# A change to a kernel

A Trainium2 kernel in raw Bass. Each change is traced through the code before it is run; then its result is given, and at the end why.

## The inputs

From the reference program:

~~~python
D_MODEL = 2048
BATCH = 1
SEQ = 256
DEPTH = 1
MLA_HEADS = 16
MLA_Q_RANK = 512
MLA_KV_RANK = 512
MLA_NOPE = 128
MLA_ROPE = 64
MLA_V = 128
MLA_QK_DIM = MLA_NOPE + MLA_ROPE
ROPE_THETA = 10000.0
FOX_HEADS = 16
FOX_HEAD_DIM = 128
FOX_FORGET_BIAS = 2.0
MLA_WIDTH = MLA_HEADS * MLA_V
FOX_WIDTH = FOX_HEADS * FOX_HEAD_DIM
MIX_WIDTH = MLA_WIDTH + FOX_WIDTH
Q_BLOCK = 128
PEER_HEADS = 8
PEER_QUERY_DIM = 256
PEER_HALF = PEER_QUERY_DIM // 2
PEER_N_KEYS = 128
PEER_N_EXPERTS = PEER_N_KEYS * PEER_N_KEYS
PEER_TOPK = 16
PEER_BLOCK = 128
NORM_EPS = 1e-6
IN_SPLIT_SIZES = (MLA_Q_RANK, MLA_KV_RANK, MLA_ROPE,
                  FOX_WIDTH, FOX_WIDTH, FOX_WIDTH, FOX_HEADS,
                  MLA_WIDTH, FOX_WIDTH)
IN_WIDTH = sum(IN_SPLIT_SIZES)
IN_SPLIT_POINTS = tuple(sum(IN_SPLIT_SIZES[:i + 1]) for i in range(len(IN_SPLIT_SIZES) - 1))
DEPTH_2 = 2
D_MIX = D_MODEL
A_HEADS = 4
A_HEAD_DIM = 128
A_QK_HALF = A_HEAD_DIM // 2
D_A = A_HEADS * A_HEAD_DIM
def setup_inputs(seed=0):
    out = dict(first_inputs(seed))
    for name, value in second_inputs(seed + 1).items():
        if name != "x":
            out[name + "_2"] = value
    return out
def setup_inputs(seed=0):
    import zlib
    import numpy as np
    out = dict(_drawn_inputs(seed))
    spreads = {}
    factors = {'mix_norm_g': 3.51,
     'b_gate': 6.904,
     'mla_q_latent_g': 7.251,
     'mla_kv_latent_g': 6.288,
     'mla_q_norm_g': 7.778,
     'mla_k_norm_g': 7.678,
     'fox_q_norm_g': 5.106,
     'fox_k_norm_g': 5.751,
     'diff_lambda_2': 6.771,
     'diff_head_gain_2': 30.409,
     'conv_b_2': 8.0,
     'conv_ln_g_2': 31.742,
     'conv_ln_b_2': 28.775}
    for name, (base, spread) in spreads.items():
        noise = np.random.default_rng([zlib.crc32(name.encode()), seed]).standard_normal(out[name].shape)
        drawn = base * np.exp(spread * noise) if base else spread * noise
        out[name] = __import__('jax').numpy.asarray(drawn.astype(out[name].dtype))
    for name, factor in factors.items():
        out[name] = (out[name] * factor).astype(out[name].dtype)
    return out
~~~

## The kernel

This version passes the check below. Parts that the changes do not touch are left out, as marked.

~~~python
import math
from contextlib import ExitStack
import numpy as np
import concourse.bass as bass
from concourse import mybir
F32 = mybir.dt.float32
U32 = mybir.dt.uint32
I32 = mybir.dt.int32
ALU = mybir.AluOpType
ACT = mybir.ActivationFunctionType
AX = mybir.AxisListType.X
P = 128
S = 256
TT = S // P
D = 2048
# ... lines 16 to 20 left out
UNIT = 2048
# ... lines 22 to 28 left out
TAPS = 31
# ... lines 30 to 38 left out
for _name, _n in COLS:
    COL[_name] = NCOLS
# ... lines 41 to 45 left out
for _name, _n in KONST:
    KOL[_name] = NKONST
    NKONST += _n
GROUPS = ["fox", "mla"] * 4
KINDS2 = ["diff", "dil", "dil"]
EMIX = [[0, 0, 4, 5, 0], [10, 6, 6, 6, 0]]
# ... lines 52 to 57 stand in the diff
BUF = []
for _n in range(2 * TT * SLOTS):
    BUF.append(min(allowed(_n), key=lambda b: max([m for m in range(_n) if BUF[m] == b], default=b - NB - 1)))
PREV = [max([m for m in range(n) if BUF[m] == BUF[n]], default=None) for n in range(2 * TT * SLOTS)]
ARRIVALS = [BUF[:n + 1].count(BUF[n]) for n in range(2 * TT * SLOTS)]
def order1():
# ... lines 64 to 73 left out
    return o + [("fin", N1 - 1, d) for d in range(4)]
def order2():
# ... lines 76 to 79 left out
    return o + [("gate", 3, q) for q in range(4)] + [("pw", 0, 0)] + [("out", 2, q) for q in range(4)] + \
        [("fin", 3, d) for d in range(4)]
# ... lines 82 to 86 left out
def width(name):
    return {"small": 1280, "r": 1024}.get(name, UNIT)
PASSES = [("a", 0), ("e", 0), ("a", 1), ("e", 1), ("b", 0, 0), ("b", 1, 0), ("b", 0, 1), ("b", 1, 1)]
CH = {}
STREAM = []
_ended = {"proj": 0, "used": 0, "bank": 0}
# ... lines 93 to 104 stand in the diff
ARRIVE = []
_sent = [0] * RING
# ... lines 107 to 113 stand in the diff
    _u += FETCHES[-1][1]
def place(p, row):
    return divmod(row + ODD[("a", 1) if p[0] == "a" else ("b", p[1], 0)], 2)
def in_pairs(units, odd):
    o = np.zeros((len(units) // 2 + 1, 2, P, UNIT), units.dtype)
    o.reshape(-1, P, UNIT)[odd:odd + len(units)] = units
    return o.transpose(0, 2, 1, 3).reshape(-1, P, 2 * UNIT)
# ... lines 121 to 128 left out
    def link(self, ins):
        self.add(ins)
        self.own()
def build(nc, a, out):
    with ExitStack() as ctx:
        def sb(name, shape, dt=F32):
            return ctx.enter_context(nc.sbuf_tensor(name, shape, dt))
        def sem(name):
            return ctx.enter_context(nc.semaphore(name))
        def v3(ap, b):
            return ap.rearrange("p (a b) -> p a b", b=b)
# ... lines 140 to 143 left out
        x_sb = sb("x_sb", [P, TT, D])
        hT = sb("hT", [P, DC, P])
        hrow = sb("hrow", [P, TT, D])
        ring = sb("ring", [P, RING, UNIT])
        rows = sb("rows", [P, NB, D])
# ... lines 149 to 155 left out
        psO = ctx.enter_context(nc.psum_tensor("psO", [P, 4, 512], F32))
# ... lines 157 to 176 left out
        msum, nmean, ssl, rsl = take(4), take(2), take(4), take(2)
        part3, shift, vart = take(2), take(2), take(6)
# ... lines 179 to 194 left out
        def wk(lo, hi):
            return work[:, lo:hi]
        q192 = v3(wk(0, 768), 192)
        q_raw, k_raw, v1 = wk(0, 512), wk(1280, 1792), wk(1792, 2304)
        rr, kr = wk(768, 1024), wk(1024, 1280)
        qT, kT1 = v3(wk(2304, 2816), P), v3(wk(2816, 3328), P)
        qrT, krT1 = v3(wk(3328, 3584), P), v3(wk(3584, 3840), P)
        S0, PT = wk(3840, 4864), wk(4864, 5888)
        mN, mT, gate = wk(5888, 6400), v3(wk(6400, 6912), P), wk(6912, 7424)
        mT_raw = wk(6400, 6912)
        cqT, ckvT = v3(wk(7424, 7936), P), v3(wk(7936, 8448), P)
# ... lines 206 to 210 left out
        S1 = wk(7424, 8448)
        u_n, glu_n = S1[:, 0:512], S1[:, 512:1024]
        convh = v3(wk(8448, 9080), P + TAPS - 1)
        cacc, csq = v3(wk(9080, 9592), P), v3(wk(3328, 3840), P)
# ... lines 215 to 220 stand in the diff
        fvc, mvc = kv[:, 2048:4096], kv[:, 6144:8192]
        mkr = v3(kv[:, 8192:9216], P)
        akc = [v3(kv[:, 3072 * l:3072 * l + 512], P) for l in range(LAYERS2)]
# ... lines 224 to 234 left out
        skT = v3(wk(3840, 5888), NK)
# ... lines 236 to 240 left out
        names = ["unit_used", "proj_ready", "bank_done", "x_in", "x_left_in", "x1_in", "in_in", "first_in", "booted", "gain_done", "gain_taken", "chunk_taken", "act_own", "dve_own", "pool_own",
                 "k_in", "h_norm", "xt_done", "xt_act", "xt_dve", "rope_arg", "rope_sin", "lam_dot", "lam_exp", "lat_scaled", "latT_done",
                 "latq_ready", "latk_ready", "f_abs", "f_log", "logf_ready", "f_done", "f_ready", "rhsF_ready", "rs_ready", "qk_ready",
                 "qkT_done", "q_turned", "rT_done", "qT_ready", "kT_ready", "s_done", "shifted", "exp_done", "p_ready", "pT_done", "PT_ready",
                 "y_done", "ysq_ready", "yss_ready", "yrs_ready", "m_ready", "mT_done", "mT_ready", "x_added", "ssx_ready",
# ... lines 246 to 252 stand in the diff
         latq_ready, latk_ready, f_abs, f_log, logf_ready, f_done, f_ready, rhsF_ready, rs_ready, qk_ready,
         qkT_done, q_turned, rT_done, qT_ready, kT_ready, s_done, shifted, exp_done, p_ready, pT_done, PT_ready,
         y_done, ysq_ready, yss_ready, yrs_ready, m_ready, mT_done, mT_ready, x_added, ssx_ready,
# ... lines 256 to 262 stand in the diff
        block = ctx.enter_context(nc.Block())
        def nk(t):
            return P * (t + 1)
# ... lines 266 to 291 left out
        def _(dve):
# ... lines 293 to 295 left out
            seen = {"xt": 0, "qkT": 0, "rT": 0, "s": 0, "exp": 0, "y": 0, "rs": 0, "bank": 0, "sc": 0}
            peer = {"n": 0, "lo": 0, "hi": 0}
            def slot():
# ... lines 299 to 305 left out
                else:
# ... lines 307 to 310 left out
                    V.scalar_tensor_tensor(out=x_sb[:, t, :], in0=row_buf(n), scalar=dots[t][:, k:k + 1], in1=x_sb[:, t, :],
# ... lines 312 to 323 left out
            def take_xT(split, how, which=range(4)):
                for r in which:
                    seen["xt"] += 1
                    if not (split and r % 2):
                        continue
                    dve.wait_ge(xt_done, seen["xt"])
# ... lines 330 to 348 left out
            def startup():
# ... lines 350 to 374 left out
                link(V.tensor_reduce(lamv[:, 0:4], v3(dprod, 64), AX, ALU.add))
# ... lines 376 to 386 left out
            def softmax_in(kind, t, i, W, u):
                seen["s"] += 1
                dve.wait_ge(s_done, seen["s"])
# ... lines 390 to 409 left out
                link(V.tensor_reduce(negm[:, 4 * u:4 * u + 4], W4, AX, ALU.max, negate=True))
# ... lines 411 to 416 left out
            def take_kT(kind, t, i, l):
                seen["qkT"] += 1
                dve.wait_ge(qkT_done, seen["qkT"])
# ... lines 420 to 422 left out
            def take_y(gate_chunk):
                seen["y"] += 1
                dve.wait_ge(exp_done, seen["exp"])
                link(V.reciprocal(linv[:, 0:4], lsum[:, 0:4]))
                dve.wait_ge(chunk_taken, gate_chunk + 1)
                dve.wait_ge(y_done, seen["y"])
# ... lines 429 to 434 left out
            def add_out(t, alpha, between=None, step=0.02):
                for d in range(4):
                    if between is not None:
                        mix(between + step * d)
                    seen["bank"] += 1
                    dve.wait_ge(bank_done, seen["bank"])
                    xv = x_sb[:, t, 512 * d:512 * (d + 1)]
                    if alpha is None:
                        V.tensor_tensor(xv, xv, psO[:, d, :], ALU.add).then_inc(x_added, 1)
                        continue
                    sum_ = msum[:, d:d + 1]
                    if t == 1:
                        link(V.tensor_tensor_reduce(out=xv, in0=xv, in1=psO[:, d, :], scale=1.0, scalar=0.0, op0=ALU.add, op1=ALU.add,
                                                    accum_out=sum_))
                        dve.sem_inc(x_added, 1)
                    else:
                        if alpha == 0.0:
                            link(V.tensor_copy(xv, psO[:, d, :]))
                        else:
                            link(V.scalar_tensor_tensor(out=xv, in0=xv, scalar=alpha, in1=psO[:, d, :], op0=ALU.mult, op1=ALU.add))
                        dve.sem_inc(x_added, 1)
                        link(V.tensor_reduce(sum_, xv, AX, ALU.add))
                    if d == 2:
# ... lines 458 to 463 stand in the diff
                turn(v3(PT[:, 0:n], P), v3(S0[:, 0:n], P))
                dve.sem_inc(PT_ready, 1)
            def layer_stats(t, r):
                nm, sh, dev, bias = nmean[:, t:t + 1], shift[:, t:t + 1], vart[:, 1:2], vart[:, 0:1]
                link(V.tensor_scalar(nm, msum[:, 3:4], part3[:, t:t + 1], -1.0 / D, ALU.add, ALU.mult))
# ... lines 469 to 479 stand in the diff
                if t == 0:
                    V.memset(vart[:, 4:5], 1.0).then_inc(booted, 1)
                    dve.wait_ge(first_in, 16)
                take_xT(split, "mix_g")
# ... lines 484 to 499 left out
                for g in range(N1):
# ... lines 501 to 513 left out
                    else:
                        mix(at_y)
                        take_y(CH["a", t, "gate", g - 1])
                        if t == 0:
                            turn(mT, v3(mN, P))
# ... lines 519 to 522 left out
                    seen["rs"] += 1
                    dve.wait_ge(rs_ready, seen["rs"])
# ... lines 525 to 554 left out
                    else:
                        seen["rT"] += 1
                        dve.wait_ge(rT_done, seen["rT"])
# ... lines 558 to 560 left out
                    seen["exp"] += 1
                    if t == 0:
# ... lines 563 to 566 left out
                        if g == 0:
                            dve.wait_ge(bgrow_in, 16)
# ... lines 569 to 572 left out
                        dve.sem_inc(gate_biased, 1)
                    mix(1.0 if t == 0 or g < N1 - 1 else 0.84)
                take_y(CH["a", t, "gate", N1 - 1])
                add_out(t, None, 0.88 if t else None, 0.04)
# ... lines 577 to 590 left out
            def experts(t, split):
# ... lines 592 to 597 left out
                take_xT(split, "ffn_g", (0, 1))
# ... lines 599 to 601 left out
                link(V.tensor_reduce(ssum[:, t:t + 1], ssx, AX, ALU.add))
                dve.sem_inc(ssum_ready, 1)
                take_xT(split, "ffn_g", (2, 3))
# ... lines 605 to 609 left out
                for d in range(4):
# ... lines 611 to 613 left out
                    own.add(V.scalar_tensor_tensor(out=hrow[:, t, w], in0=x_sb[:, t, w], scalar=rsh[:, t:t + 1],
                                                   in1=psO[:, d, :] if t else grow[:, w], op0=ALU.mult, op1=ALU.mult))
# ... lines 616 to 620 left out
                for i in range(4):
                    stage(EMIX[t][1 + i])
                    seen["sc"] += 1
                    dve.wait_ge(sc_done, seen["sc"])
                    link(V.tensor_copy(sc, v3(psO[:, i, :], NK)))
# ... lines 626 to 637 left out
                    for c, (op, amount) in enumerate(((ALU.logical_shift_right, 4), (ALU.bitwise_and, 15))):
# ... lines 639 to 642 left out
                        link(V.tensor_reduce((p0, p1)[c], v3(eq, TOPK), AX, ALU.add))
# ... lines 644 to 653 left out
            def weigh(t):
                tv = v3(gates[t], TOPK)
                dve.wait_ge(top_exp, t + 1)
                link(V.tensor_reduce(tks[:, 0:8], tv, AX, ALU.add))
# ... lines 658 to 668 left out
            def apply_ln(t):
                if t == 0:
                    dve.wait_ge(lnrow_in, 64)
                for d in range(4):
                    w = slice(512 * d, 512 * (d + 1))
                    own.add(V.scalar_tensor_tensor(out=hrow[:, 1, w], in0=x_sb[:, t, w], scalar=nmean[:, t:t + 1], in1=ln_g[:, w],
                                                   op0=ALU.add, op1=ALU.mult))
                    if t == 1 and d == 0:
                        layer_rs(1, 4)
                    own.own()
                    V.scalar_tensor_tensor(out=x_sb[:, t, w], in0=hrow[:, 1, w], scalar=rsl[:, t:t + 1], in1=ln_b[:, w],
                                           op0=ALU.mult, op1=ALU.add).then_inc(x_norm, 1)
# ... lines 681 to 700 stand in the diff
                if r == 1:
                    V.memset(convh[:, :, 0:TAPS - 1], 0.0).then_inc(conv_head, 1)
                for g, kind in enumerate(KINDS2):
                    i = max(g - 1, 0)
                    at_y, at_kT, at_s = (early[:3], (0.2, 0.6, 0.65), (0.12 * last, 0.36 * last, 0.39 * last))[g]
# ... lines 706 to 709 left out
                    if g:
# ... lines 711 to 716 left out
                        if t == 1:
                            turn(mT, v3(mN, P))
# ... lines 719 to 721 left out
                    if g == 2:
                        mix(0.24 * last)
                        if t == 1:
                            dve.wait_ge(conv_done, l + 1)
                            link(V.tensor_reduce(crs, cacc.rearrange("p c s -> p s c"), AX, ALU.add))
# ... lines 727 to 731 left out
                        if t == 1:
                            dve.wait_ge(csq_ready, r)
                            link(V.tensor_reduce(cmean, csq.rearrange("p c s -> p s c"), AX, ALU.add))
# ... lines 735 to 749 left out
                    if t == 0 and g == 1:
                        dve.wait_ge(diag_used, TAPS * (l + 1))
                        for c in range(CC):
                            own.add(V.tensor_scalar(cacc[:, c, :], psO[:, 0, P * c:P * (c + 1)], col("conv_b", l * CC + c), None, ALU.add))
# ... lines 754 to 761 left out
                    seen["exp"] += 1
                    if t == 1 and kind != "diff":
                        turn_P(t)
                    if kind == "diff":
                        mix(early[3])
                        softmax_in(kind, t, i, S1, 1)
                        seen["exp"] += 1
                        dve.wait_ge(exp_done, seen["exp"])
# ... lines 770 to 777 left out
                        if t == 0:
                            dve.sem_inc(p_ready, 1)
                        else:
# ... lines 781 to 787 stand in the diff
                if t == 1:
                    turn(mT, v3(mN, P))
                    dve.sem_inc(mT_ready, 1)
# ... lines 791 to 794 left out
                if t == 1:
                    turn(mTc, v3(mN, P))
                    dve.sem_inc(mT_ready, 1)
                if r == 1:
                    add_out(t, ALPHA, 0.92)
                    mix(1.0)
                    layer_end(l, t, r)
                elif r == 2:
                    mix(1.0)
                else:
                    add_out(t, ALPHA if l == 0 else 0.0)
                    layer_end(l, t, r)
            def layer_end(l, t, r):
                layer_stats(t, r)
                if r < 4:
                    layer_rs(t, r)
                if l == 0:
                    for d in range(4):
                        xv = x_sb[:, t, 512 * d:512 * (d + 1)]
                        V.tensor_scalar(xv, xv, nmean[:, t:t + 1], rsl[:, t:t + 1], ALU.add, ALU.mult).then_inc(xh_ready, 1)
# ... lines 815 to 818 left out
            def diff_y(l, r, gate_chunk):
                seen["y"] += 1
# ... lines 821 to 844 left out
        def _(pool):
            own = Count(pool, pool_own)
            T = nc.gpsimd.tensor_tensor
            def gather(n):
# ... lines 849 to 856 left out
                if PREV[n] is not None:
# ... lines 858 to 860 left out
            def conv(l, t, step):
# ... lines 862 to 866 left out
                if step == 0:
                    pool.wait_ge(h_in, 2 * t + l + 1)
                    head = convh[:, :, 0:TAPS - 1]
                    own.link(nc.gpsimd.tensor_copy(head, hist[l]))
# ... lines 871 to 882 left out
                pool.dma_start(dst, a[name]).then_inc(in_in, 16)
            for n in range(4 * SLOTS):
                gather(n)
# ... lines 886 to 894 stand in the diff
            sp.dma_start(x_sb[:, 0, 0:D // 2], a["x"][:, 0, 0:D // 2]).then_inc(x_left_in, 16)
            sp.dma_start(x_sb[:, 0, D // 2:D], a["x"][:, 0, D // 2:D]).then_inc(x_in, 16)
            for u, many in FETCHES:
                p, row, n, how, count = STREAM[u]
                if (p, row) == (("b", 0, 1), 0):
                    sp.wait_ge(row_used, 4 * SLOTS - 4)
                for old in range(u - RING, u - RING + many):
                    if old >= 0:
                        _, _, _, was, reached = STREAM[old]
                        sp.wait_ge({"proj": proj_ready, "used": unit_used, "bank": bank_done}[was], reached)
# ... lines 905 to 907 left out
                else:
# ... lines 909 to 912 left out
                    else:
                        sp.dma_start(ring[:, s, 0:n], src[:, UNIT * half:UNIT * half + n]).then_inc(arrived[s], 16)
                if u == 8:
                    sp.dma_start(x_sb[:, 1, :], a["x"][:, 1, :]).then_inc(x1_in, 16)
                    sp.dma_start(v3(bgrow, 512), bass.AP(tensor=a["gate_bias"].tensor, offset=1024, ap=[[0, P], [1536, 8], [1, 512]])).then_inc(bgrow_in, 16)
            for d in range(4):
                w = slice(512 * d, 512 * (d + 1))
                sp.wait_ge(x_norm, 4 + d + 1)
                sp.dma_start(out[:, 1, w], x_sb[:, 1, w]).then_inc(out_sem, 16)
            sp.wait_ge(out_sem, 16 * 4)
        @block.scalar
        def _(act):
            own = Count(act, act_own)
            A = nc.scalar.activation
            seen = {"xt": 0, "qkT": 0, "rT": 0, "shift": 0, "pT": 0, "m": 0, "pq": 0, "x": 0, "turned": 0}
            def taken(key):
                act.wait_ge(proj_ready, CH[key] + 1)
                return psP[:, CH[key] % 2, :]
            def rsqrt_(dst, src, scale, eps, bias=None):
                own.link(A(dst, src, ACT.Ln, bias=eps, scale=scale))
                return A(dst, dst, ACT.Exp, scale=-0.5, **({} if bias is None else {"bias": kc(bias)}))
            def norm_x(t):
                own.link(A(hrow[:, t, :], x_sb[:, t, :], ACT.Square, accum_out=rsx[:, t:t + 1]))
# ... lines 936 to 940 left out
                else:
                    for d in range(4):
                        w = slice(512 * d, 512 * (d + 1))
                        A(hrow[:, t, w], x_sb[:, t, w], ACT.Copy, scale=rsx[:, t:t + 1]).then_inc(h_norm, 1)
            def take_xT(split, how, which=range(4)):
                for r in which:
                    seen["xt"] += 1
                    if split and r % 2:
                        continue
                    act.wait_ge(xt_done, seen["xt"])
# ... lines 951 to 968 left out
            def exps(W, t, u):
                seen["shift"] += 1
                act.wait_ge(shifted, seen["shift"])
# ... lines 972 to 976 left out
            def take_PT(t):
                seen["pT"] += 1
                act.wait_ge(pT_done, seen["pT"])
                n = HG * nk(t)
                A(PT[:, 0:n], psX[:, :, :].rearrange("p b s -> p (b s)")[:, 0:n], ACT.Copy).then_inc(PT_ready, 1)
            def take_mT(dst, scale=None):
                seen["m"] += 1
                act.wait_ge(mT_done, seen["m"])
                (A(dst, v3(psX[:, 0, :], P), ACT.Copy) if scale is None else
                 A(dst, v3(psX[:, 0, :], P), ACT.Copy, scale=scale)).then_inc(mT_ready, 1)
            def take_qT(gain=None):
                seen["qkT"] += 1
                act.wait_ge(qkT_done, seen["qkT"])
                (A(qT, v3(psX[:, 0, :], P), ACT.Copy, scale=col(gain)) if gain else
                 A(qT, v3(psX[:, 0, :], P), ACT.Copy)).then_inc(qT_ready, 1)
            def layer1(t, split):
                if t == 0:
                    act.wait_ge(first_in, 16)
                take_xT(split, "mix_g")
# ... lines 996 to 1017 left out
                for g in range(N1):
# ... lines 1019 to 1058 left out
                    if t and g and kind == "fox":
                        take_mT(mT)
                    A(value_parts(kind, i, 0, t)[-1], taken(("a", t, "v", g)), ACT.Copy, **byk).then_inc(chunk_taken, 1)
                    if t and g and kind == "mla":
                        take_mT(mT)
                    if turned(t, g):
                        seen["turned"] += 1
                        act.wait_ge(q_turned, seen["turned"])
# ... lines 1067 to 1069 left out
                    if kind == "mla" and not turned(t, g):
                        seen["rT"] += 1
                        act.wait_ge(rT_done, seen["rT"])
# ... lines 1073 to 1076 left out
                    if t == 0:
                        act.wait_ge(gate_biased, g + 1)
# ... lines 1079 to 1087 left out
                take_mT(mT)
# ... lines 1089 to 1094 left out
            def experts(t, split):
                def square(d):
                    act.wait_ge(x_added, 4 * t + d + 1)
                    w = slice(512 * d, 512 * (d + 1))
                    own.add(A(hrow[:, t, w], x_sb[:, t, w], ACT.Square, accum_out=ssx[:, d:d + 1]))
                for d in range(3):
                    square(d)
                take_xT(split, "ffn_g", (0,))
# ... lines 1103 to 1105 left out
                take_xT(split, "ffn_g", (1, 2, 3))
# ... lines 1107 to 1122 left out
            def diagonals(l, t, k0, k1):
                if t:
                    return
                for k in range(k0, k1):
                    n = l * TAPS + k
                    if n >= 2:
                        act.wait_ge(diag_used, n - 1)
                    for c in range(CC):
                        ins = A(diag[n % 2][:, c, :], ident, ACT.Copy, scale=col("conv_w", (l * CC + c) * TAPS + k))
                    ins.then_inc(diag_ready, 1)
# ... lines 1133 to 1139 stand in the diff
                    act.dma_start(bias2[:, :, 0:P], a["bias_t"][:, :, 0:P]).then_inc(bias_in, 16)
                    act.dma_start(lnc_far, a["log_count"][:, :, 0:P]).then_inc(bias_in, 16)
                A(glu_n, taken(("b", l, t, "glu", 0)), ACT.Sigmoid).then_inc(chunk_taken, 1)
                for g, kind in enumerate(KINDS2):
# ... lines 1144 to 1164 left out
                    if g and t == 0:
                        take_mT(mT, headg[:, l:l + 1] if g == 1 else None)
# ... lines 1167 to 1201 left out
                if t == 0:
                    take_mT(mT)
                else:
                    act.wait_ge(mT_ready, 2 * N1 + 4 * (r - 1) + 3)
# ... lines 1206 to 1212 stand in the diff
                act.dma_start(dst, bass.AP(tensor=a[name].tensor, offset=at_, ap=[[0, P], [1, D]])).then_inc(lnrow_in, 16)
# ... lines 1214 to 1226 stand in the diff
            startup()
            layer1(0, True)
            experts(0, True)
# ... lines 1230 to 1237 left out
        def _(pe):
            MM = nc.tensor.matmul
            TR = nc.tensor.transpose
            n_ = {"u": 0, "xt": 0, "act": 0, "dve": 0, "q": 0, "k": 0, "shift": 0, "exp": 0, "pT": 0, "m": 0, "mT": 0, "l1": 0, "pass": 0,
                  "rhs": 0}
            def unit():
                u = n_["u"]
                n_["u"] += 1
                s, reached = ARRIVE[u]
                pe.wait_ge(arrived[s], reached)
                return ring[:, u % RING, :]
            def begin(key):
                c = CH[key]
# ... lines 1251 to 1253 left out
            def units(c, q0, q1, nu, src, wide=512, begun=False):
                for q in range(q0, q1):
                    w = v3(unit()[:, 0:4 * wide], wide)
                    for k in range(4):
                        kk = 4 * q + k
# ... lines 1259 to 1265 stand in the diff
                    for j in range(4):
                        c = 4 * r + j
                        last = TR(psX[:, r % 2, P * j:P * (j + 1)], src[:, P * c:P * (c + 1)], ident)
                    last.then_inc(xt_done, 1)
# ... lines 1270 to 1277 stand in the diff
                    if q < 2:
                        turn(q + 2)
# ... lines 1280 to 1296 stand in the diff
                    last.then_inc(bank_done, 1)
            def no_a_step():
                n_["q"] += 1
# ... lines 1300 to 1302 left out
            def no_e_step():
                n_["m"] += 1
                pe.wait_ge(m_ready, n_["m"])
                n_["mT"] += 1
            def a_step(kind):
                pe.wait_ge(mT_ready, n_["mT"])
# ... lines 1309 to 1326 left out
            def b_step(kind, t, i, l, u):
                pe.wait_ge(qT_ready, n_["q"])
                pe.wait_ge(kT_ready, n_["k"])
                if u:
                    pe.wait_ge(shifted, n_["shift"])
                X, keys = score_view(t), key_parts(kind, i, l, t)
                plain = kind != "fox" or t == 0
                if not plain:
                    n_["rhs"] += 1
                    pe.wait_ge(rhsF_ready, n_["rhs"])
                    for b in range(t + 1):
                        MM(psX[:, b, :], ones[0:16, :], rhsF[:, 512 * b:512 * (b + 1)], start=True, stop=False)
# ... lines 1339 to 1342 left out
                for j in range(HG):
                    for m, kT in enumerate(keys):
                        o = scores_of(j, m)
                        if kind == "diff":
                            h = slice(64 * u, 64 * u + 64)
                            last = MM(o, qT[h, j, :], kT[h, j, :], start=True, stop=True)
                        elif kind == "mla":
                            MM(o, qT[:, j, :], kT[:, j, :], start=(j % 2 == 0 and m == 0), stop=False)
                        else:
                            bank_ends = m == t and (j == HG - 1 or (t == 1 and j == 1))
                            last = MM(o, qT[:, j, :], kT[:, j, :], start=plain, stop=(plain or bank_ends))
                if kind == "mla":
                    for j in range(HG):
                        h = slice(64 * (j // 2), 64 * (j // 2) + 64)
                        for m, krT in enumerate(rope_parts(i, t)):
                            last = MM(scores_of(j, m), qrT[h, j % 2, :], krT[h, j % 2, :], start=False, stop=(j % 2 == 1 and m == t))
                last.then_inc(s_done, 1)
                n_["shift"] += 1
                n_["exp"] += 1
            def c_step(t, combined=None):
                if combined is None:
# ... lines 1364 to 1366 left out
                X, W = score_view(t), heads_of(S0, t)
# ... lines 1368 to 1372 left out
            def d_step(kind, t, i, l, v_chunk):
# ... lines 1374 to 1376 left out
                for j in range(HG):
                    for m, v in enumerate(vals):
                        last = MM(psX[:, 1, P * j:P * (j + 1)], PT4[:, j, P * m:P * (m + 1)], v[:, P * j:P * (j + 1)],
                                  start=(m == 0), stop=(m == t))
                last.then_inc(y_done, 1)
            def e_step():
                n_["m"] += 1
                pe.wait_ge(m_ready, n_["m"])
                pe.wait_ge(mT_ready, n_["mT"])
# ... lines 1386 to 1388 left out
                n_["mT"] += 1
# ... lines 1390 to 1395 left out
            def forget_sums(t):
# ... lines 1397 to 1400 left out
                MM(psX[:, 0, 0:16], tri, logf[:, t, :], start=True, stop=(t == 0))
                if t:
                    MM(psX[:, 0, 0:16], ones, logf[:, 0, :], start=False, stop=True)
                last = MM(psX[0:16, 0, P:2 * P], logf[:, t, :], tri, start=True, stop=(t == 0))
                if t:
                    last = MM(psX[0:16, 0, P:2 * P], logf[:, 0, :], ones, start=False, stop=True)
                last.then_inc(f_done, 1)
            def gate_begin(t, g):
# ... lines 1409 to 1414 left out
                MM(psP[:, c % 2, :], selb[:, P * m:P * (m + 1)], bgt, start=True, stop=False)
                return c
            def layer1(t, split):
# ... lines 1418 to 1421 left out
                if t == 0:
                    x_first(split, x_sb[:, 0, :], x_here, ("a", t, "cq", 0))
                else:
                    x_first(split, hrow[:, t, :], lambda r: pe.wait_ge(h_norm, 2 + r), ("a", t, "cq", 0))
                units(begin(("a", t, "ckv", 0)), 0, 4, 4, hT)
                c = begin(("a", t, "small", 0))
                w = v3(unit()[:, 0:1280], 80)
                for k in range(DC):
                    last = MM(psP[:, c % 2, 0:80], hT[:, k, :], w[:, k, :], start=(k == 0), stop=(k == DC - 1))
# ... lines 1431 to 1434 left out
                def outs(k0, k1, g):
                    pe.wait_ge(mT_ready, n_["mT"])
                    out_units(k0, k1, mT, (lambda: pe.wait_ge(sc_taken, 4 * t)) if g == 1 else None)
                for g in range(N1):
# ... lines 1439 to 1477 left out
                    else:
# ... lines 1479 to 1486 left out
                        if turned(t, g):
# ... lines 1488 to 1493 left out
                            continue
# ... lines 1495 to 1516 left out
                fin_units(mT)
                n_["pass"] += 1
            def experts(t, split):
# ... lines 1520 to 1527 left out
                def scores(i):
                    pe.wait_ge(pqT_ready, 4 * t + i + 1)
                    if i == 0:
                        pe.wait_ge(sk_in, 16 * (t + 1))
                        pe.wait_ge(x_added, 4 * (t + 1))
                        if t == 1:
                            pe.wait_ge(gain_taken, 1)
                    for j in range(4):
                        last = MM(psO[:, i, P * j:P * (j + 1)], (qT, kT1)[i % 2][:, j, :], skT[:, 4 * i + j, :], start=True, stop=True)
                    last.then_inc(sc_done, 1)
                x_first(split, x_sb[:, t, :], lambda r: pe.wait_ge(x_added, 4 * t + r + 1), ("e", t, "pq", 0),
# ... lines 1539 to 1548 left out
            def gain_over():
                for d in range(4):
                    for j in range(4):
                        last = MM(psO[:, d, P * j:P * (j + 1)], col("ffn_g", 4 * d + j).to_broadcast([P, P]), ident, start=True, stop=True)
                    last.then_inc(gain_done, 1)
            def layer2(l, t, split):
                r = 2 * t + l + 1
                before = 8 + 4 * (2 * t + l)
# ... lines 1557 to 1563 stand in the diff
                        if t == 0:
                            taps(k + 2 * (q - q0), min(k + 2 * (q - q0) + 2, TAPS))
                def taps(k0, k1):
                    for k in range(k0, k1):
# ... lines 1568 to 1572 left out
                        for m in range(CC):
                            last = MM(psO[:, 0, P * m:P * (m + 1)], diag[n % 2][:, m, :], convh[:, m, k:k + P], start=(k == 0 and m == 0),
# ... lines 1575 to 1578 left out
                def outs(k0, k1, g):
                    pe.wait_ge(mT_ready, n_["mT"])
                    if t == 0 and g == 1 and k0 == 0:
                        pe.wait_ge(conv_dve, l + 1)
# ... lines 1583 to 1588 stand in the diff
                        MM(psO[:, c // 4, P * (c % 4):P * (c % 4 + 1)], hT[:, c, :], aid, start=False, stop=False)
                e_move = no_e_step if t else e_step
                def c_move(t_, combined=None):
                    no_c_step() if t_ else c_step(t_, combined)
# ... lines 1593 to 1595 left out
                for g, kind in enumerate(KINDS2):
# ... lines 1597 to 1612 left out
                    if g == 2:
                        if t:
                            pe.wait_ge(csum_ready, 2 * l + 1)
                            MM(psX[:, 1, 0:P], ones, crs, start=True, stop=True).then_inc(cm_done, 1)
                        else:
                            pe.wait_ge(conv_dve, l + 1)
                            for m in range(CC):
                                last = MM(psX[:, 1, 0:P], ones, cacc[:, m, :], start=(m == 0), stop=(m == CC - 1))
                            last.then_inc(cm_done, 1)
                        units(c, 0, 2, 4, hT)
                        if t:
                            pe.wait_ge(csum_ready, 2 * l + 2)
                            MM(psX[:, 1, P:2 * P], ones, cmean, start=True, stop=True).then_inc(cv_done, 1)
                        else:
                            pe.wait_ge(csq_ready, r)
                            for m in range(CC):
                                last = MM(psX[:, 1, P:2 * P], ones, csq[:, m, :], start=(m == 0), stop=(m == CC - 1))
# ... lines 1630 to 1668 left out
                e_move()
                units(c, 2, 4, 4, hT)
                c = begin2("pw", 0)
                pe.wait_ge(conv_act, r)
# ... lines 1673 to 1680 stand in the diff
            experts(1, False)
            layer2(0, 0, False)
            layer2(1, 0, False)
            layer2(0, 1, True)
# ... lines 1685 to 1691 left out
def tile_k(w):
    k, n = w.shape
    o = w.reshape(k // P, P, n).transpose(1, 0, 2).reshape(P, -1)
    return np.pad(o, ((0, 0), (0, UNIT - o.shape[1])))
def stream1(i):
# ... lines 1697 to 1700 left out
    for name, g, q in order1():
# ... lines 1702 to 1705 left out
        if name in ("cq", "ckv"):
            units.append(tile_k(w[k, start[name]:start[name] + 512]))
        elif name == "small":
            units.append(tile_k(np.concatenate([w[:, 1024:1088], w[:, 7232:7248]], axis=1)))
        elif name == "gate":
            units.append(tile_k(w[k, start["gates"] + 512 * mine:start["gates"] + 512 * (mine + 1)]))
        elif name == "out":
            units.append(wo[512 * mine + P * q:512 * mine + P * (q + 1)])
        elif name == "fin":
            units.append(tile_k(wo[512 * mine:512 * (mine + 1), 512 * q:512 * (q + 1)]))
        elif kind == "fox":
            c = start["f" + name] + 512 * n
            units.append(tile_k(w[k, c:c + 512]))
        else:
            part = {"q": qu[:, heads, 0:P], "r": qu[:, heads, P:192], "k": ku[:, heads, 0:P], "v": ku[:, heads, P:256]}[name]
            units.append(tile_k(part.reshape(LAT, -1)))
# ... lines 1722 to 1724 left out
def stream2(w, wo, pw):
# ... lines 1726 to 1728 left out
    for name, g, q in order2():
        k = slice(512 * q, 512 * (q + 1))
        if name == "pw":
            units.append(tile_k(pw))
            continue
        if name == "out":
            units.append(wo[512 * g + P * q:512 * g + P * (q + 1)])
            continue
        if name == "fin":
            units.append(tile_k(wo[512 * g:512 * (g + 1), 512 * q:512 * (q + 1)]))
            continue
# ... lines 1740 to 1745 left out
        units.append(tile_k(w[k, c:c + 512]))
    return np.stack(units)
def layouts(i):
# ... lines 1749 to 1751 left out
    o["w1"] = in_pairs(stream1(i), ODD["a", 1])
    wq = i["w_peer_q"][0]
    o["wq"] = np.stack([tile_k(wq[512 * q:512 * (q + 1), 512 * c:512 * (c + 1)]) for c in range(4) for q in range(4)])
    o["w2"] = np.stack([in_pairs(stream2(i["w_in_2"][l], i["w_out_2"][l], i["conv_pw_2"][l]), ODD["b", l, 0]) for l in range(LAYERS2)])
# ... lines 1756 to 1779 left out
        np.eye(P, dtype=f), vec(i["mix_norm_g"][0]), np.ones((P, P), f), upper, np.eye(P, dtype=f) * f(ALPHA), mask,
# ... lines 1781 to 1800 left out
~~~

## The check

Each version is built for the chip and then run in the instruction-level simulator with its race detector on. The run must end, and the outputs must be finite and agree with the reference within bounds. A version can fail by a data race, a semaphore race, a deadlock, NaN or inf, wrong values, a read of memory that it has not written, or a refusal by the build. The simulator fills memory that was never written with NaN and refuses most reads of bytes that still belong to an earlier tile. The race detector takes semaphore waits and drains, with what follows from them, as order. Queue order serves between TensorE's matmuls and transposes, except in the row-tile case below; on another engine it does not order a compute instruction's write after an earlier compute instruction's read, whatever the distance. It also counts as data races, when nothing orders them, two engines on one PSUM bank and 32-partition quadrant, reads included; two matmuls from different row tiles of one tiling mode into one bank and quadrant; and two Pool instructions in which different Q7 cores both read or both write the same 16 partitions, the cores being counted from each operand's start partition. A wait on an engine's compute instruction covers its earlier compute instructions. Most reads of SBUF or PSUM bytes last written under another tensor's name are refused, padding included.

## Change 1, to the kernel above

~~~diff
--- before.py
+++ after.py
@@ -52,6 +52,8 @@
 MIX1 = [14, 28, 21, 35, 21, 34, 20, 33, 25]
 GELU1 = 4
 EARLY = 0.25
+LATE = 2
+TURN = {1: 1, 3: 2, 2: 3, 4: 4}
 MIX2 = [[20, 33, 63], [43, 32, 53]]
 def allowed(n):
     return list(range(NB - 1)) + ([NB - 1] if n >= 15 else []) + ([NB] if 24 <= n < 228 or n >= 256 else [])
@@ -93,12 +95,18 @@
 for _p in PASSES:
     _order = order1() if _p[0] == "a" else order2() if _p[0] == "b" else [("pq", i, q) for i in range(4) for q in range(4)]
     for _row, (_name, _g, _q) in enumerate(_order):
+        if _p == ("b", 1, 0) and _name == "fin" and _q >= LATE:
+            continue
         _kind = GROUPS[_g] if _p[0] == "a" else "n"
         _how = "bank" if _name == "fin" else "proj" if ends_chunk(_kind, _name, _q) else "used"
         if _how == "proj":
             CH[_p + (_name, _g)] = _ended["proj"]
         _ended[_how] += 1
         STREAM.append((_p, _row, width(_name), _how, _ended[_how]))
+    if _p == ("b", 0, 1):
+        for _d in range(LATE, 4):
+            _ended["bank"] += 1
+            STREAM.append((("b", 1, 0), len(_order) - 4 + _d, UNIT, "bank", _ended["bank"]))
 PAIRED = {("a", 1): 24, ("b", 0, 0): 8, ("b", 1, 0): 8}
 ODD = {_p: [_u for _u, _s in enumerate(STREAM) if _s[0] == _p][0] % 2 for _p in PAIRED}
 FETCHES = []
@@ -107,7 +115,7 @@
 _u = 0
 while _u < len(STREAM):
     _two = _u % 2 == 0 and _u + 1 < len(STREAM) and STREAM[_u][0] in PAIRED and STREAM[_u + 1][0] == STREAM[_u][0] \
-        and STREAM[_u][1] >= PAIRED[STREAM[_u][0]] and STREAM[_u][2] == STREAM[_u + 1][2] == UNIT
+        and STREAM[_u][1] >= PAIRED[STREAM[_u][0]] and (STREAM[_u][1] + ODD[STREAM[_u][0]]) % 2 == 0 and STREAM[_u + 1][1] == STREAM[_u][1] + 1 and STREAM[_u][2] == STREAM[_u + 1][2] == UNIT
     FETCHES.append((_u, 2 if _two else 1))
     _sent[_u % RING] += 1
     ARRIVE += [(_u % RING, 16 * _sent[_u % RING])] * FETCHES[-1][1]
@@ -215,6 +223,7 @@
         hist = [v3(wk(9592 + 120 * l, 9712 + 120 * l), TAPS - 1) for l in range(LAYERS2)]
         crs, cmean = wk(512, 640), wk(640, 768)
         mTc = qT
+        mT_late = v3(wk(768, 1280), P)
         diag = [csq, cacc]
         maskF = v3(wk(512, 1024), P)
         fkc, mkc = v3(kv[:, 0:2048], P), v3(kv[:, 4096:6144], P)
@@ -246,7 +255,7 @@
                  "ssum_ready", "rsx_ready", "grow_in", "sk_in", "pqT_done", "pqT_ready", "sc_done", "sc_taken", "top_sub",
                  "top_exp", "ids_ready", "row_used", "gelu_done", "x_final", "bias_in", "h_gated", "hT_done", "h_in", "conv_done", "conv_head", "diag_ready", "diag_used", "csum_ready", "conv_dve",
                  "cm_done", "cc_ready", "csq_ready", "cv_done", "crs_ready", "cn_ready", "conv_act", "xh_ready",
-                 "lnrow_in", "x_norm", "out0_sem", "out_sem", "bgrow_in", "gate_biased", "ln_part", "sq_done", "var_ready", "sd_ready"]
+                 "lnrow_in", "x_norm", "late_added", "out0_sem", "out_sem", "bgrow_in", "gate_biased", "ln_part", "sq_done", "var_ready", "sd_ready"]
         sems = {n: sem(n) for n in names}
         (unit_used, proj_ready, bank_done, x_in, x_left_in, x1_in, in_in, first_in, booted, gain_done, gain_taken, chunk_taken, act_own, dve_own, pool_own,
          k_in, h_norm, xt_done, xt_act, xt_dve, rope_arg, rope_sin, lam_dot, lam_exp, lat_scaled, latT_done,
@@ -256,7 +265,7 @@
          ssum_ready, rsx_ready, grow_in, sk_in, pqT_done, pqT_ready, sc_done, sc_taken, top_sub,
          top_exp, ids_ready, row_used, gelu_done, x_final, bias_in, h_gated, hT_done, h_in, conv_done, conv_head, diag_ready, diag_used, csum_ready, conv_dve,
          cm_done, cc_ready, csq_ready, cv_done, crs_ready, cn_ready, conv_act, xh_ready,
-         lnrow_in, x_norm, out0_sem, out_sem, bgrow_in, gate_biased, ln_part, sq_done, var_ready, sd_ready) = (sems[n] for n in names)
+         lnrow_in, x_norm, late_added, out0_sem, out_sem, bgrow_in, gate_biased, ln_part, sq_done, var_ready, sd_ready) = (sems[n] for n in names)
         arrived = [sem(f"unit_arrived{i}") for i in range(RING)]
         row_in = [sem(f"row_in{b}") for b in range(NB + 1)]
         N_IN = 4
@@ -458,6 +467,24 @@
                         link(V.tensor_reduce(part3[:, t:t + 1], msum[:, 0:3], AX, ALU.add))
                         link(V.tensor_scalar(shift[:, t:t + 1], part3[:, t:t + 1], -1.0 / 1536, None, ALU.mult))
                         dve.sem_inc(ln_part, 1)
+            def take_sums():
+                for d in range(4):
+                    if d < LATE:
+                        seen["bank"] += 1
+                    dve.wait_ge(bank_done, seen["bank"])
+                    V.tensor_copy(x_sb[:, 0, 512 * d:512 * (d + 1)], psO[:, d, :]).then_inc(x_added, 1)
+            def add_late():
+                for d in range(LATE, 4):
+                    seen["bank"] += 1
+                    dve.wait_ge(bank_done, seen["bank"])
+                    xv = x_sb[:, 0, 512 * d:512 * (d + 1)]
+                    V.tensor_tensor(xv, xv, psO[:, d - LATE, :], ALU.add).then_inc(late_added, 1)
+                dve.wait_ge(late_added, 4 - LATE)
+                dve.wait_ge(x_added, 16)
+                link(V.tensor_reduce(msum, v3(x_sb[:, 0, :], 512), AX, ALU.add))
+                link(V.tensor_reduce(part3[:, 0:1], msum[:, 0:3], AX, ALU.add))
+                link(V.tensor_scalar(shift[:, 0:1], part3[:, 0:1], -1.0 / 1536, None, ALU.mult))
+                dve.sem_inc(ln_part, 1)
             def turn_P(t):
                 dve.wait_ge(exp_done, seen["exp"])
                 n = HG * nk(t)
@@ -469,11 +496,11 @@
                 link(V.tensor_tensor(dev, nm, sh, ALU.subtract))
                 link(V.tensor_tensor(dev, dev, dev, ALU.mult))
                 link(V.tensor_scalar(dev, dev, -1.0, 1e-5, ALU.mult, ALU.add))
-                dve.wait_ge(sq_done, r)
+                dve.wait_ge(sq_done, TURN[r])
                 link(V.scalar_tensor_tensor(out=bias, in0=ssl[:, 0:1], scalar=1.0 / D, in1=dev, op0=ALU.mult, op1=ALU.add))
                 dve.sem_inc(var_ready, 1)
             def layer_rs(t, r):
-                dve.wait_ge(sd_ready, r)
+                dve.wait_ge(sd_ready, TURN[r])
                 link(V.reciprocal(rsl[:, t:t + 1], vart[:, 2:3]))
             def layer1(t, split):
                 stage(MIX1[0] if t else 0)
@@ -681,20 +708,22 @@
             def layer2(l, t, split):
                 r = 2 * t + l + 1
                 stage(MIX2[l][0] if t == 0 else 0)
-                early, last = (EARLY, 0.35, 0.45, 0.6) if l == 0 else (0.3, 0.83, 0.87, 0.92), (1.0, 1.1)[l]
+                early, last = (EARLY, 0.6, 0.65, 0.8) if l == 0 else (0.3, 0.83, 0.87, 0.92), (1.0, 1.1)[l]
                 if l == 0:
                     take_xT(split, "copy")
                 else:
                     take_xT(split, "ln")
                 if r == 3:
-                    add_out(0, 0.0)
-                    layer_end(1, 0, 2)
+                    take_sums()
                     link(V.tensor_scalar(x_sb[:, 1, :], x_sb[:, 1, :], ALPHA, None, ALU.mult))
                     dve.wait_ge(bias_in, 64)
                     add_mask(slice(0, P), lnc_far)
                 if r == 4:
+                    dve.wait_ge(lnrow_in, 64)
                     link(V.scalar_tensor_tensor(out=x_sb[:, 1, :], in0=x_sb[:, 1, :], scalar=ALPHA, in1=ln_g0, op0=ALU.mult, op1=ALU.mult))
                     link(V.scalar_tensor_tensor(out=x_sb[:, 1, :], in0=ln_b0, scalar=ALPHA, in1=x_sb[:, 1, :], op0=ALU.mult, op1=ALU.add))
+                    add_late()
+                    layer_end(1, 0, 2)
                 mix(early[0])
                 dve.wait_ge(chunk_taken, CH["b", l, t, "glu", 0] + 1)
                 V.tensor_tensor(u_n, u_n, glu_n, ALU.mult).then_inc(h_gated, 1)
@@ -781,7 +810,7 @@
                             turn_P(t)
                     if g < 2:
                         mix(1.0)
-                if l == 0 and t == 1:
+                if l == 1 and t == 1:
                     apply_ln(0)
                 mix(0.64 * last)
                 take_y(CH["b", l, t, "gate", 2])
@@ -886,9 +915,8 @@
             for l in range(LAYERS2):
                 for step in range(2 * TAPS):
                     conv(l, 1, step)
-                if l == 0:
-                    pool.wait_ge(x_norm, 4)
-                    pool.dma_start(out[:, 0, :], x_sb[:, 0, :]).then_inc(out0_sem, 16)
+            pool.wait_ge(x_norm, 4)
+            pool.dma_start(out[:, 0, :], x_sb[:, 0, :]).then_inc(out0_sem, 16)
             pool.wait_ge(out0_sem, 16)
         @block.sync
         def _(sp):
@@ -1133,7 +1161,7 @@
             def layer2(l, t, split):
                 r = 2 * t + l + 1
                 take_xT(split, "copy" if l == 0 else "ln")
-                if l == 0 and t == 1:
+                if l == 1 and t == 1:
                     layer_squares(0, 2)
                 A(u_n, taken(("b", l, t, "u", 0)), ACT.Copy).then_inc(chunk_taken, 1)
                 if r == 3:
@@ -1206,7 +1234,7 @@
                 A(gate, taken(("b", l, t, "gate", 3)), ACT.Silu).then_inc(chunk_taken, 1)
                 A(q_raw, taken(("b", l, t, "pw", 0)), ACT.Copy).then_inc(chunk_taken, 1)
                 if t == 0:
-                    take_mT(mTc)
+                    take_mT(mT_late if l else mTc)
                 if r != 2:
                     layer_squares(t, r)
             def ln_row(dst, name, at_):
@@ -1214,13 +1242,16 @@
             def layer_squares(t, r):
                 junk = wk(3840, 5888)
                 own.link(A(vart[:, 3:4], kc("one"), ACT.Sqrt))
-                act.wait_ge(ln_part, r)
+                act.wait_ge(ln_part, TURN[r])
+                if r == 2:
+                    act.wait_ge(late_added, 4 - LATE)
                 own.add(A(junk[:, 0:1536], x_sb[:, t, 0:1536], ACT.Square, bias=shift[:, t:t + 1], accum_out=ssl[:, 0:1]))
                 own.own()
                 act.sem_inc(sq_done, 1)
-                act.wait_ge(x_added, 8 + 4 * r)
+                if r != 2:
+                    act.wait_ge(x_added, 8 + 4 * r)
                 own.link(A(junk[:, 1536:2048], x_sb[:, t, 1536:2048], ACT.Square, bias=shift[:, t:t + 1], accum_out=ssl[:, 1:2]))
-                act.wait_ge(var_ready, r)
+                act.wait_ge(var_ready, TURN[r])
                 A(vart[:, 2:3], ssl[:, 1:2], ACT.Sqrt, scale=1.0 / D, bias=vart[:, 0:1]).then_inc(sd_ready, 1)
             def y_count(l, t):
                 return 2 * N1 + 3 * (2 * t + l) + 1
@@ -1259,7 +1290,7 @@
                         last = MM(psP[:, c % 2, 0:wide], src[:, kk, :], w[:, k, :], start=(kk == 0 and not begun),
                                   stop=(kk == 4 * nu - 1))
                     last.then_inc(proj_ready if q == nu - 1 else unit_used, 1)
-            def x_first(split, src, ready, key, between=None):
+            def x_first(split, src, ready, key, between=None, head=None, mid=None):
                 back = []
                 def turn(r):
                     ready(r)
@@ -1270,8 +1301,12 @@
                     who = "dve" if split and r % 2 else "act"
                     n_[who] += 1
                     back.append(({"dve": xt_dve, "act": xt_act}[who], n_[who]))
+                if head is not None:
+                    head()
                 turn(0)
                 turn(1)
+                if mid is not None:
+                    mid()
                 c = begin(key)
                 for q in range(4):
                     pe.wait_ge(*back[q])
@@ -1280,17 +1315,23 @@
                     elif q == 2 and between is not None:
                         between()
                     units(c, q, q + 1, 4, hT)
-            def out_units(k0, k1, src, first, last_group=False):
+            def out_units(k0, k1, src, first, ends=4):
                 if first and k0 == 0:
                     first()
                 for k in range(k0, k1):
                     w = v3(unit(), 512)
                     for d in range(4):
-                        last = MM(psO[:, d, :], src[:, k, :], w[:, d, :], start=(bool(first) and k == 0), stop=False)
+                        last = MM(psO[:, d, :], src[:, k, :], w[:, d, :], start=(bool(first) and k == 0), stop=(k == 3 and d >= ends))
                     last.then_inc(unit_used, 1)
-            def fin_units(src):
+            def late_unit(d):
+                pe.wait_ge(x_added, 16 + d - LATE + 1)
+                w = v3(unit(), 512)
+                for k in range(4):
+                    last = MM(psO[:, d - LATE, :], mT_late[:, k, :], w[:, k, :], start=(k == 0), stop=(k == 3))
+                last.then_inc(bank_done, 1)
+            def fin_units(src, upto=4):
                 pe.wait_ge(mT_ready, n_["mT"])
-                for d in range(4):
+                for d in range(upto):
                     w = v3(unit(), 512)
                     for k in range(4):
                         last = MM(psO[:, d, :], src[:, k, :], w[:, k, :], start=False, stop=(k == 3))
@@ -1557,7 +1598,8 @@
                 if l == 0:
                     x_first(split, x_sb[:, t, :], lambda r_: pe.wait_ge(x_final, t + 1), ("b", l, t, "u", 0))
                 else:
-                    x_first(split, x_sb[:, t, :], lambda r_: pe.wait_ge(xh_ready, 4 * t + r_ + 1), ("b", l, t, "u", 0))
+                    x_first(split, x_sb[:, t, :], lambda r_: pe.wait_ge(xh_ready, 4 * t + r_ + 1), ("b", l, t, "u", 0), None,
+                            (lambda: late_unit(LATE)) if t else None, (lambda: late_unit(LATE + 1)) if t else None)
                 def conv_units(c, q0, q1, k):
                     for q in range(q0, q1):
                         units(c, q, q + 1, 4, hT)
@@ -1583,6 +1625,8 @@
                     out_units(k0, k1, mT, free_O if g == 1 else None)
                 def free_O():
                     pe.wait_ge(x_added, before)
+                    if r == 4:
+                        pe.wait_ge(late_added, 4 - LATE)
                     pe.wait_ge(sc_taken, 8)
                 def residual():
                     for c in range(DC):
@@ -1673,8 +1717,8 @@
                 units(c, 0, 1, 1, cacc)
                 outs(0, 2, 3)
                 e_move()
-                out_units(2, 4, mT, None)
-                fin_units(mTc)
+                out_units(2, 4, mT, None, LATE if r == 2 else 4)
+                fin_units(mT_late if r == 2 else mTc, LATE if r == 2 else 4)
             layer1(0, True)
             experts(0, True)
             layer1(1, False)
~~~

### Trace

1. Hunks in order.
- LATE=2 and TURN={1:1,3:2,2:3,4:4}.
- STREAM: pass ("b",1,0) loses fin d=2,3. They are appended after ("b",0,1).
- FETCHES: the pair condition gains row parity and adjacency.
- mT_late = work[768:1280]; new semaphore late_added.
- DVE: take_sums, add_late; TURN on sq_done and sd_ready; new `early` fractions; the r==3 and r==4 blocks; apply_ln(0) moves from r=3 to r=4.
- Pool: the out[:,0] store moves after both conv loops.
- ACT: layer_squares(0,2) moves to r=4; take_mT targets mT_late for l=1, t=0; waits by TURN.
- PE: x_first head/mid, late_unit, fin_units upto, out_units ends, free_O late_added.

2. Does the unit order match PE consumption? In r=2, `fin_units(..., LATE)` takes d=0,1, and the stream skips q>=2. In r=3, PE takes everything up to four fin units. In r=4, `head()` takes one unit, `mid()` the next, and only then come `begin(key)` and the u units. The stream has b01, late 2, late 3, b11. The rows are len-4+2 and len-4+3, the last two of order2, so the weights are the right ones.

3. bank_done by hand: a0 4, a1 8, b00 12, b10 14, b01 18, late 19 and 20, b11 24. On DVE, take_sums moves seen["bank"] to 13 and 14, and d=2,3 wait again for 14. r=3 add_out reaches 18, add_late 19 and 20, r=4 21 to 24. These agree. SP's `reached` values come from the same counters.

4. Are banks 2 and 3 complete when take_sums copies them on bank_done 14? PE issues out_units(2,4) before fin d=0. Matmuls complete in program order, and a wait on an instruction covers earlier ones. `stop=(k == 3 and d >= ends)` closes banks 2,3 at the last out unit. Where residual() is called is left out; every printed line after outs(0,2,3) shows no call, so it lies before the stop. The copy is clean.

5. Pairing. Removing two units and adding two back leaves the start parity of b11 unchanged and shifts b01 by an even number. Passes ("b",x,1) are not in PAIRED. For late units, u even alone would not prove that the two rows share one stored pair. The new `(row + ODD) % 2 == 0` with row adjacency requires it; otherwise two single fetches use place(). At the end of b10 the next stream entry is another pass, so no false pair forms.

6. late_unit PSUM reuse. For d=2: wait x_added 17, then write psO[:,0]. x_added is 8 after the first layer, 12 after r=1, 16 after take_sums, 17 to 20 in r=3. So 17 means bank 0 was read by DVE in r=3, and 18 bank 1. DVE may still read banks 2 and 3, which are other banks. start=True clears only its own bank. The next psO writer in r=4 is out_units behind free_O, which waits x_added 20 and `late_added, 4 - LATE`, which is 2. Both DVE reads of banks 0,1 are covered.

7. add_late read-after-write on DVE: the tensor_tensor reads x_sb[:,0,1024:1536], last written by take_sums without link. DVE waits bank_done 19; PE posted that after x_added 17, which is past the four copies. Ordered. The sums then wait late_added 2 and x_added 16 before `V.tensor_reduce(msum, ...)`; the [P,4] shape fits take(4). part3 and shift use column 0, while r=3 uses column 1. The msum readers of r=3 are behind linked instructions.

8. Value: r=2 uses alpha 0.0, a plain copy of PSUM. Now x = sum of outs and residual, plus the late 512-row product in chunks 2 and 3. Same result up to rounding.

9. Statistic order. ACT runs squares in the order r=1, r=3, r=2, r=4. DVE ends layers in the same order. ln_part, sq_done, var_ready and sd_ready reach 1,2,3,4, as TURN says. For r=2 ACT waits ln_part 3 and late_added 2, so columns 1536:2048 are final without an x_added wait. ssl[:,0:1] is rewritten by ACT after var_ready 2, when DVE has read it. vart[:,2:3] is rewritten after var_ready 3, after the linked reciprocal of r=3. vart[:,0:1] is rewritten by DVE after sd_ready 2, so ACT's read is over.

10. Could r=4 deadlock? PE head needs x_added 17 and an arrived unit; DVE gives 17 in r=3 add_out. PE then turns 0 and 1, mid needs 18, and the transposes proceed. ACT take_xT ends, then layer_squares(0,2) waits ln_part 3. DVE take_xT ends; it waits lnrow_in 64, bank_done 20, posts ln_part, waits sq_done 3. ACT posts it before touching chunk u. PE may stall at a later chunk until ACT takes it, but the late units lie behind PE by then. No cycle.

11. Does mT_late survive from the end of r=2 to r=4? ACT writes 768:1280 in take_mT; PE reads it in fin_units after mT_ready, and again in late_unit. Printed neighbours in the second block: q_raw 0:512, crs 512:640, cmean 640:768, k_raw 1280:1792. rr, kr and maskF overlap it; rr and kr serve the mla steps, while maskF's uses are not printed. Views at lines 206-210, 224-234 and 236-240 are left out, so a hidden r=3 user cannot be excluded; none is shown. The writer and both reads use the one name work, and the fill is complete (4 x 128 columns).

12. junk = work[3840:5888] at the start of r=4: ACT already wrote it at the end of r=3 with own.own and link, and the first square of r=2 follows linked instructions. Later exps on ACT come after the second, linked square. PE's r=3 reads of PT preceded the x_added 20 that ACT waited for.

13. Removed waits. r=3 no longer waits lnrow_in before apply_ln; the r==4 block reading ln_g0 now has its own `dve.wait_ge(lnrow_in, 64)`, added for that. apply_ln(0) in r=4 writes hrow[:,1]; apply_ln(1) rewrites it. The x_sb products of the first call are followed by linked DVE instructions in take_y and add_out, whose waits cover those reads. nmean and rsl column 0 are kept, r=4 writing column 1. apply_ln(0) comes after layer_end(1,0,2) in DVE order.

14. Output: x_norm is 4 after apply_ln(0), 8 at the end. Pool waits 4 after its convs; SP waits 5 to 8. Pool's convs do not need x_norm in the printed lines. The `early` fractions 0.25, 0.6, 0.65, 0.8 rise and end at mix(1.0); what mix does per step is left out.

15. take_sums overwrites x_sb[:,0], whose xhat PE transposed at r=2; bank_done 13 lies after those transposes. DVE operands for late adds are one PSUM and one SBUF input, a legal form.

16. Weighing: counts, orders and banks agree. The riskiest new access is the PE read of mT_late a pass after its write, resting on the free gap 768:1280; for the PSUM reuse, `pe.wait_ge(x_added, 16 + d - LATE + 1)` closes it. The expectation is that the version passes, with residual doubt in the unprinted views.

Verdict before the run: it passes the check (chance of passing: 84 in 100).

### Result

The version passed the check. It also gave the right result on a Trainium2 chip.

## Why change 1 passed

A near version failed with a data race:

~~~text
RaceCondition: Single-core race (core 0)
READ(rows) without proper synchronization with prior op WRITE(rows) that updates lnrow_in to 48, but this READ only waited on lnrow_in >= 0. The prior op is SDMA packets on HWDGE queue of Activation (qActDynamicHW) engines 0,1,2,3,4,5,6,7,8,9,10,11,12,13,14,15 (#10 on engine 0).
Prior Instruction I-9291 : ACT DMACopy out=[dt.float32@rows_set+4096:[[12288, 128], [1, 2048]]] in=[dt.float32@in_ln_g_set:[[0, 128], [1, 2048]]] queue=qActDynamicHW mode=Copy oob_is_err=True cce_op=AluOpType.bypass single_packet=False ant_dge_precooked=True  update:S[lnrow_in]+=16
[cut]
~~~

From that version to this one:

~~~diff
--- before.py
+++ after.py
@@ -720,4 +720,5 @@
                     add_mask(slice(0, P), lnc_far)
                 if r == 4:
+                    dve.wait_ge(lnrow_in, 64)
                     link(V.scalar_tensor_tensor(out=x_sb[:, 1, :], in0=x_sb[:, 1, :], scalar=ALPHA, in1=ln_g0, op0=ALU.mult, op1=ALU.mult))
                     link(V.scalar_tensor_tensor(out=x_sb[:, 1, :], in0=ln_b0, scalar=ALPHA, in1=x_sb[:, 1, :], op0=ALU.mult, op1=ALU.add))
~~~

The easiest place to break was the DVE read of `ln_g0` and `ln_b0` in the `r == 4` block. Before the change, DVE called `apply_ln(0)` in the pass with `l == 0 and t == 1`, and its `if t == 0: dve.wait_ge(lnrow_in, 64)` preceded that block. The change moves the call to `l == 1 and t == 1`, after the block, so that wait arrives too late. The added `dve.wait_ge(lnrow_in, 64)` now stands directly before the first read.

The near version lacks only this line. Its message says that a READ of `rows` "only waited on lnrow_in >= 0", while the prior WRITE, ACT's DMA of `in_ln_g_set`, is the one that updates `lnrow_in` to 48. The READ instruction is not printed; it is likely the `scalar_tensor_tensor` with `in1=ln_g0`.

The deciding rule is in the Trainium skill's DMA page: data has landed only once the full semaphore increment has arrived. Four row loads of 16 make 64, so waiting for the total covers all of them.

The late units hold by their own waits. `pe.wait_ge(x_added, 16 + d - LATE + 1)` frees banks 0 and 1 at 17 and 18. `late_added` at 2 keeps the next `out_units` off those banks.

The trace in hindsight. The forecast was right. Step 13 decided it: it saw that the moved `apply_ln(0)` took its `lnrow_in` wait along, and that the `r==4` block has its own, which is exactly what the near version lacks. The recount agrees: `bank_done` 4, 8, 12, 14, 18, 20, 24, and `x_added` 8, 12, 16, 20. Steps 4, 11 and 14 rested partly on left-out lines: the call of `residual()`, the hidden views over `work[768:1280]`, and `mix`. The pass shows that none of them broke this build in the simulator, and the chip run gave the right result. The last step ranked `mT_late` as the riskiest access, above the DVE read of the LayerNorm rows.

To carry over. When a call holding an engine's only wait on a DMA semaphore is moved later, list every read on that engine between the old and new positions, and check that each is still covered by a wait for the full count of all the loads it depends on.
